# A change to a kernel

A Trainium2 kernel in raw Bass. Each change is traced through the code before it is run; then its result is given, and at the end why.

## The inputs

From the reference program:

~~~python
D_MODEL = 2048
BATCH = 1
SEQ = 256
DEPTH = 2
DEC_BATCH = 8
DEC_SEQ = 4
PAST_LEN = 2048
PAGE_SIZE = 128
SSM_WIDTH = D_MODEL // 2
ATTN_WIDTH = D_MODEL - SSM_WIDTH
SSM_CH = 16
SSM_GROUPS = SSM_WIDTH // SSM_CH
SSM_STATE = 64
DT_MIN = 1e-3
DT_MAX = 1e-1
HEAD_DIM = 128
N_HEADS = ATTN_WIDTH // HEAD_DIM
N_KV_HEADS = 2
GQA = N_HEADS // N_KV_HEADS
KV_WIDTH = N_KV_HEADS * HEAD_DIM
N_BRANCH = 3
CMP_LEN = 32
CMP_STRIDE = 16
CMP_HIDDEN = HEAD_DIM
SEL_LEN = 64
N_SEL = 16
WINDOW = 512
WIN_QBLK = 128
SEL_QBLK = 64
FORCED_SCORE = 1e4
D_FF = -(-8 * D_MODEL // (3 * 256)) * 256
NORM_EPS = 1e-6
IN_SPLITS = (SSM_WIDTH,) + tuple(SSM_WIDTH + ATTN_WIDTH + i * KV_WIDTH for i in range(7))
IN_WIDTH = SSM_WIDTH + ATTN_WIDTH + 6 * KV_WIDTH + N_HEADS * N_BRANCH
kernel_name = 'hymba_s5_nsa_decode_step'
~~~

The reference program's inputs, by name, type and shape:

~~~text
x_prompt: float32 [1, 256, 2048]
x_sample: float32 [8, 4, 2048]
cache_cmp_kv: float32 [2, 160, 128, 2, 2, 128]
cache_slc_kv: float32 [2, 160, 128, 2, 2, 128]
state_win_kv: float32 [2, 8, 512, 2, 2, 128]
state_ssm: float32 [2, 8, 64, 64, 2]
page_table: int32 [8, 16]
norm_mix: float32 [2, 2048]
w_in: float32 [2, 2048, 3608]
ssm_a_re: float32 [2, 64, 64]
ssm_a_im: float32 [2, 64, 64]
ssm_log_dt: float32 [2, 64]
ssm_b_re: float32 [2, 64, 64, 16]
ssm_b_im: float32 [2, 64, 64, 16]
ssm_c_re: float32 [2, 64, 16, 64]
ssm_c_im: float32 [2, 64, 16, 64]
ssm_d: float32 [2, 64, 16]
ssm_w_glu: float32 [2, 1024, 1024]
q_norm: float32 [2, 128]
k_norm_cmp: float32 [2, 128]
k_norm_slc: float32 [2, 128]
k_norm_win: float32 [2, 128]
cmp_w1_k: float32 [2, 4096, 128]
cmp_b1_k: float32 [2, 128]
cmp_w2_k: float32 [2, 128, 128]
cmp_w1_v: float32 [2, 4096, 128]
cmp_b1_v: float32 [2, 128]
cmp_w2_v: float32 [2, 128, 128]
norm_ssm_out: float32 [2, 1024]
norm_attn_out: float32 [2, 1024]
w_out: float32 [2, 2048, 2048]
norm_ffn: float32 [2, 2048]
w_ffn_gate: float32 [2, 2048, 5632]
w_ffn_up: float32 [2, 2048, 5632]
w_ffn_down: float32 [2, 5632, 2048]
~~~

## The kernel

This version passes the check below. Parts that the changes do not touch are left out, as marked.

~~~python
from contextlib import ExitStack
import numpy as np
import concourse.bass as bass
from concourse import mybir
F32 = mybir.dt.float32
F32R = mybir.dt.float32r
I32 = mybir.dt.int32
ALU = mybir.AluOpType
ACT = mybir.ActivationFunctionType
AXX = mybir.AxisListType.X
P = 128
L = 2
D_MODEL, SEQ, NB, NT = 2048, 256, 8, 4
SMP = NB * NT
TOK = SEQ + SMP
PAST, PAGE, NPG, WIN = 2048, 128, 16, 512
KC = D_MODEL // P
D_FF = 5632
MF = D_FF // 256
NQ, NKV, GQA, HD = 8, 2, 4, 128
SC = 8
NCMP, NCMP_P = 127, 15
NBLK, NSEL, SEL = 33, 16, 64
CH = 16
NPAIR, QP = 32, 8
# ... lines 26 to 30 left out
STEP = 2 * TOK
T_Q, T_KC, T_VC, T_KS, T_VS, T_KW, T_VW, NTILE = 8, 16, 18, 20, 22, 24, 26, 28
C_MIX, C_FFN, C_NSSM, C_NATT, C_D, C_QN, C_KS, C_KW, C_KC, C_B1, NPAR = 0, 16, 32, 40, 48, 56, 57, 58, 59, 60, 62
K_ID, K_ONE, K_DS, K_DW, K_DC, K_DCP, K_D1, K_SLR, K_SLH, K_G, K_FRC = range(11)
def constant_table():
    r = np.arange(P)
    t, s = r[:, None], np.arange(SMP)[None, :]
    b, step, g = (r % 32) // NT, r % NT, r // 32
# ... lines 39 to 50 left out
    blk = np.arange(NBLK)
# ... lines 52 to 56 left out
    return np.concatenate(parts, 1).astype(np.float32), [int(a) for a in at]
def tie_table():
    i = np.arange(NBLK)
    return np.tile((i[None, :] < i[:, None]).reshape(1, -1), (64, 1)).astype(np.float32)
# ... lines 61 to 67 stand in the diff
cache0_full cache1_full cache0_used cache1_used conv_done conv_evac hid_pre hid_ready w2_done ck_evac
ckn_sq ckn_stat ckn_var ckn_root ck_normed
q_copied ps_done ps_max p_exp p_ready pt_done pt_evac po_done po_evac
# ... lines 71 to 77 stand in the diff
def build(nc, T):
    _, at = constant_table()
# ... lines 80 to 82 left out
    S = dict(zip(SEMS, handles))
    def sb(name, shape, dt=F32):
        return stack.enter_context(nc.sbuf_tensor(name, shape, dt))
# ... lines 86 to 88 left out
    ident, ones = const(K_ID), const(K_ONE)
    XT = sb("residual", [P, KC, TOK])
    WR = sb("weight_slots", [P, 2, 16, 256])
    HC = sb("normed", [P, KC, TOK])
    PR = sb("params", [P, NPAR])
    SQ = sb("squares", [P, 2, TOK])
    NV = sb("norm_var", [P, 2, TOK])
    NR = sb("norm_rstd", [P, 2, TOK])
    PG = sb("page_numbers", [1, NB * NPG], I32)
# ... lines 98 to 105 left out
    PJ = sb("projected", [P, NTILE, TOK])
    ZB = sb("ssm_out", [P, SC, TOK])
# ... lines 108 to 111 left out
    VRF = sb("v_rows", [P, 3 * 2 * 2 * HD])
# ... lines 113 to 115 left out
    AR = sb("arena", [P, ARENA])
    PS = [stack.enter_context(nc.psum_tensor(f"banks{i}", [P, 2, 512], F32)) for i in range(4)]
    def bank(i):
        return PS[i // 2][:, i % 2, :]
# ... lines 120 to 126 left out
    s_hs, s_bn, s_cb, s_bbn, s_bbs, s_cbs, s_t1, s_t2, s_pwr, s_pwi, s_h0, s_hl, s_ca, s_c1, s_c2, s_lam = carve(
        [QP * 2 * TOK, 2048, 2048, 512, 512, 512, 1920, 1920, 512, 512, 512, 576, 256, 256, 256, 26 * 32])
    HS = s_hs.rearrange("p (j r t) -> p j r t", j=QP, r=2)
# ... lines 130 to 133 left out
    CBS = s_cbs.rearrange("p (j r x) -> p j r x", j=QP, r=2)
    PWR = s_pwr.rearrange("p (j i) -> p j i", j=NPAIR)
    PWI = s_pwi.rearrange("p (j i) -> p j i", j=NPAIR)
    H0 = s_h0.rearrange("p (j r b) -> p j r b", j=NPAIR, r=2)
    HL = s_hl.rearrange("p (j r b) -> p j r b", j=NPAIR, r=2)
    CA = s_ca.rearrange("p (j r c) -> p j r c", j=QP, r=2)
    def lam(i, n=1):
        return s_lam[:, 32 * i:32 * (i + n)]
    c_t0, c_t1, c_hid, c_hb = carve([8192, 8192, 508, 256])
    CTB = [x.rearrange("p (g h k i c) -> p g h k i c", g=NPG, h=2, k=2, i=16) for x in (c_t0, c_t1)]
    HID = [c_hid[:, 254 * i:254 * i + 254] for i in range(2)]
    ubuf = PJ[:, 0:8, :].rearrange("p a b -> p (a b)")
    zbuf = ZB[:, :, :].rearrange("p a b -> p (a b)")
    CW = 2 * NCMP
    CKP = ubuf[:, 0:CW].rearrange("p (h c) -> p h c", h=2)[:, :, 0:NCMP_P]
    CK = ubuf[:, CW:CW * (NB + 1)].rearrange("p (b h c) -> p b h c", b=NB, h=2)
# ... lines 150 to 167 left out
    SCM = a_c.rearrange("p (k s) -> p k s", k=2)
    KR = [a_ring[:, 1024 * n:1024 * n + 1024].rearrange("p (g h s) -> p g h s", g=4, h=2) for n in range(4)]
    vbufs = [(a_ring, a_qp[:, 0:1024]), (a_s, a_qp[:, 1024:2048])]
    VG = [[r[:, 1024 * n:1024 * n + 1024].rearrange("p (g h d) -> p g h d", g=4, h=2) for n in range(4)]
          + [w_.rearrange("p (g h d) -> p g h d", g=4, h=2)] for r, w_ in vbufs]
    QPF = a_qp
    QPD = a_qp.rearrange("p (k b r) -> p k b r", k=2, b=NB)
    QA = a_qa.rearrange("p (k r) -> p k r", k=2)
    PTS = a_pt.rearrange("p (n k r) -> p n k r", n=23, k=2)
    SEL3 = a_pt[0:64, 0:3267].rearrange("p (n a) -> p n a", n=3)
    PPD = a_pt[0:64, 3267:3399]
    SCR = a_pt[0:64, 3400:3433]
# ... lines 180 to 183 left out
    full = [S["slot0_full"], S["slot1_full"]]
    used = [S["slot0_used"], S["slot1_used"]]
# ... lines 186 to 188 left out
    with nc.Block() as block:
        @block.sync
        def _(sp):
# ... lines 192 to 202 left out
        def _(dve):
            dve.memset(AR[:, 0:1024], 0.0).then_inc(S["zero_set"], 1)
    nc.all_engine_barrier(sems_to_clear=range(handles[0].num, handles[-1].num + 1))
    with nc.Fori(0, L) as lay:
        with nc.Block() as block:
            def pages(eng, name, ring, n, i, free, count, sem):
                first = 0 if eng is nc.sync else 2
                p = [eng.value_load(PG[0:1, bass.ds(i + first + g, 1)], min_val=0, max_val=159) for g in range(2)]
                eng.wait_ge(free, count)
                for g in range(2):
# ... lines 213 to 225 stand in the diff
                    if n >= 2 or not isinstance(later, int):
                        sp.wait_ge(used[n % 2], n // 2 + later)
                    sp.dma_start(dst, src).then_inc(full[n % 2], 16)
# ... lines 229 to 232 left out
                def stream(name, first, count, k=16, peel=0, skip=0):
                    for i in range(peel):
                        slot_load(first + i, 0, slot(i, k), row(name, lay * count + i))
                    with sp.Fori(peel // 2 + skip, count // 2) as i:
                        for s in range(2):
                            if first < J_OUT:
                                sp.wait_ge(used[s], first // 2 + i)
# ... lines 240 to 267 left out
                sp.wait_ge(used[1], J_OUT // 2)
                sp.dma_start(slot(1), row("w_out", lay * 8 + 1)).then_inc(full[1], 16)
# ... lines 270 to 274 left out
            def _(pool):
                def row(name, i):
                    return T[name][bass.ds(i, 1)].rearrange("a p x -> p (a x)")
                pool.dma_start(PR[:, :], row("params", lay)).then_inc(S["params_in"], 16)
                pool.dma_start(lam(0, 3), row("lam", lay)).then_inc(S["ssm_in"], 16)
                pool.dma_start(s_bn, row("ssm_b", lay)).then_inc(S["ssm_in"], 16)
                pool.dma_start(s_cb, row("ssm_c", lay)).then_inc(S["ssm_in"], 16)
                pool.dma_start(s_h0, row("ssm_h0", lay)).then_inc(S["ssm_in"], 16)
# ... lines 283 to 288 stand in the diff
                        .then_inc(S["state_kept"], 2)
                pool.wait_ge(S["state_kept"], 8)
                pool.dma_start(row("ssm_last", lay), s_hl).then_inc(S["states_out"], 16)
                pool.wait_ge(S["qk_normed"], 6)
# ... lines 293 to 297 left out
                pool.wait_ge(S["scan_done"], 4)
                with pool.Fori(0, NB // 2) as b2:
                    for h in range(2):
                        with pool.Fori(0, NPG) as g:
                            pool.wait_ge(S[f"cache{h}_used"], b2 + 1)
                            page = pool.value_load(PG[0:1, bass.ds(b2 * 2 * NPG + h * NPG + g, 1)], min_val=0, max_val=159)
# ... lines 304 to 307 left out
                pool.dma_start(SEL3[:, 2, :], T["ties"]).then_inc(S["tie_in"], 16)
# ... lines 309 to 316 left out
                with pool.Fori(0, NB // 2) as i:
                    for hb in range(2):
                        values(pool, i, hb, "more")
                for n in range(8):
                    pool.wait_ge(S["x_hi"], n + 1)
                    c = slice(4 * (n % 4), 4 * (n % 4) + 4)
# ... lines 323 to 329 stand in the diff
                for c in range(count):
                    if c >= 2:
                        act.wait_ge(S[n + "_stat"], c - 1)
                    act.activation(SQ[:, c % 2, :], src(c), ACT.Square).then_inc(S[n + "_sq"], 1)
            def norm_sum(pe, n, count, dst):
                for c in range(count):
                    pe.wait_ge(S[n + "_sq"], c + 1)
                    pe.matmul(dst, ones, SQ[:, c % 2, :], start=c == 0, stop=c == count - 1).then_inc(S[n + "_stat"], 1)
            def norm_root(act, n, k, v, r):
                act.wait_ge(S[n + "_var"], k)
                act.activation(r, v, ACT.Sqrt).then_inc(S[n + "_root"], 1)
            def norm_var(dve, n, k, stat, v, width):
                dve.wait_ge(S[n + "_stat"], k)
                dve.tensor_scalar(v, stat, 1.0 / width, EPS, ALU.mult, ALU.add).then_inc(S[n + "_var"], 1)
            def norm_recip(dve, n, k, v, r, t):
                dve.wait_ge(S[n + "_root"], k)
                dve.reciprocal(r, r)
                dve.drain()
                dve.tensor_tensor(t, r, r, ALU.mult)
                dve.drain()
                dve.scalar_tensor_tensor(out=t, in0=t, scalar=-0.5, in1=v, op0=ALU.mult, op1=ALU.mult)
                dve.drain()
                dve.scalar_tensor_tensor(out=r, in0=t, scalar=1.5, in1=r, op0=ALU.add, op1=ALU.mult)
                dve.drain()
            def norm_all(dve, n, src, dst, gain, count, stat=4):
                norm_var(dve, n, count, bank(stat)[:, 0:TOK], NV[:, 0, :], count * P)
                norm_recip(dve, n, 1, NV[:, 0, :], NR[:, 0, :], NV[:, 1, :])
# ... lines 357 to 362 stand in the diff
            def _(pe):
                for n, v in (("cache0_used", 1), ("cache1_used", 1), ("ps_done", 2), ("pt_done", 2)):
                    pe.drain().then_inc(S[n], v)
                norm_sum(pe, "mix", KC, bank(4)[:, 0:TOK])
                def products(s, wait, rhs, banks_, k=16, start=True, stop=True, first=0):
                    pe.wait_ge(full[s], wait)
                    for m in range(2):
                        for c in range(k):
                            mm = pe.matmul(banks_[:, m, 0:TOK], WR[:, s, c, 128 * m:128 * m + 128], rhs(first + c),
                                           start=start and c == 0, stop=stop and c == k - 1)
                    mm.then_inc(used[s], 1)
# ... lines 374 to 380 left out
                def turn_b(n):
                    pe.wait_ge(S["bbar_ready"], n)
                    for r in range(2):
                        for t in range(2):
                            mm = pe.transpose(bank(4)[:, 256 * r + 128 * t:256 * r + 128 * t + 128],
                                              BBN[:, r, 4 * t:4 * t + 4, :].rearrange("p j x -> p (j x)"), ident)
                    mm.then_inc(S["bbar_turned"], 1)
                def bu(q, n):
                    pe.wait_ge(S["bbar_evac"], n)
                    for j in range(QP):
                        o = 32 * (j % 4)
                        for r in range(2):
                            k = 2 * j + r
                            pe.wait_ge(S["bu_evac"], q * 16 + k + 1)
                            pe.matmul(bank(6 + k % 2)[:, 0:TOK], BBS[o:o + 32, r, j // 4, :],
                                      NV[o:o + 32, j // 4, :],
# ... lines 397 to 402 stand in the diff
                        o = 32 * (j % 4)
                        for r in range(2):
                            mm = pe.matmul(PS[2][o:o + 32, j // 4, 0:TOK], CBS[:, j, r, :], HS[:, j, r, :],
                                           start=r == 0, stop=r == 1, tile_position=(0, o))
                    mm.then_inc(S["y_done"], 1)
# ... lines 408 to 418 left out
                with pe.Fori(0, 2) as i:
                    for s in range(2):
                        pe.wait_ge(S["proj_evac"], 2 * i + s + 11)
                        products(s, 96 + 16 * i, hc, PS[s])
                pe.wait_ge(S["gate_w_in"], 16)
                pe.wait_ge(S["proj_evac"], 16)
                for c in range(KC):
# ... lines 426 to 441 stand in the diff
                    for i, tile in enumerate([T_VS, T_VS + 1, T_VW, T_VW + 1]):
# ... lines 443 to 454 stand in the diff
                    pe.wait_ge(full[k], 16 * (J_W1 // 2 + 1))
                W1 = [WR[:, k, :, :].rearrange("p a b -> p (a b)").rearrange("p (l h) -> p l h", h=HD) for k in range(2)]
                for k in range(2):
                    for l in range(32):
                        mm = pe.matmul(bank(k)[:, 0:2 * NCMP_P], W1[k][:, l, :],
                                       PJ[:, T_KC + 2 * k:T_KC + 2 * k + 2, l:l + 16 * (NCMP_P - 1) + 1:16],
                                       start=l == 0, stop=l == 31)
                    mm.then_inc(S["conv_done"], 1)
                def second(k, item):
                    pe.wait_ge(S["hid_ready"], 2 * item + k + 1)
                    pe.wait_ge(S["ck_evac"], 2 * item + k + 1)
                    if k == 0:
                        mm = pe.matmul(bank(2)[:, 0:CW], W2[:, 0, :], HID[0], start=True, stop=True)
                    else:
                        for h in range(2):
                            mm = pe.matmul(bank(3)[0:NCMP, 128 * h:128 * h + 128], HID[1][:, NCMP * h:NCMP * h + NCMP],
# ... lines 471 to 476 left out
                with pe.Fori(0, NB // 2) as b2:
                    for hb in range(2):
                        item = 2 * b2 + hb
                        pe.wait_ge(S[f"cache{hb}_full"], b2 * 256 + 256)
                        for k in range(2):
                            pe.wait_ge(S["conv_evac"], 2 * item + k + 1)
                            for half in range(2):
                                for i in range(16):
                                    mm = pe.matmul(bank(k)[:, 256 * half:256 * half + 256]
# ... lines 486 to 582 left out
                for n in range(12):
                    if n >= 6:
                        pe.wait_ge(S["st_evac"], n - 5)
                    for m, (src, x, w) in enumerate(blocks[2 * n:2 * n + 2]):
                        for k in range(NKV):
                            mm = pe.transpose(bank(banks_[n % 6])[0:w, 256 * m + 128 * k:256 * m + 128 * k + 128],
# ... lines 589 to 594 stand in the diff
                    pe.matmul(o, VR[0:SMP, 2, 1, k, :], PTS[0:SMP, 21, k, :], start=False, stop=False, skip_group_check=True)
                    for b in range(NB):
# ... lines 597 to 621 stand in the diff
                    pe.wait_ge(S["wl_ready"], u + hf + 1)
                    w = len(outs) * P
                    for m, out in enumerate(outs):
                        if more is not None:
                            more(m)
                        for c in range(k):
                            col = slice(c * w + P * m, c * w + P * m + P)
                            for i, (wt, x) in enumerate(((WH, XH), (WH, XL), (WL, XH))):
                                mm = pe.matmul(out, wt[:, hf, col], x[:, rhs + c, :], start=begin and c == 0 and i == 0,
                                               stop=hf == 1 and c == k - 1 and i == 2, skip_group_check=True)
                    mm.then_inc(S["split_used"], 1)
# ... lines 633 to 658 left out
            def _(act):
# ... lines 660 to 683 left out
                def c_slot(q):
# ... lines 685 to 694 left out
                with act.Fori(0, 3) as q:
                    b_slot(q + 1)
                    for s in range(2):
                        act.wait_ge(used[s], q + 3)
# ... lines 699 to 703 left out
                with act.Fori(0, 2) as i:
                    for s in range(2):
                        act.wait_ge(used[s], i + 6)
# ... lines 707 to 725 stand in the diff
                                   bias=PR[:, C_B1 + k:C_B1 + k + 1]).then_inc(S["hid_ready"], 1)
                def squares(item):
                    act.wait_ge(S["ck_evac"], 2 * item + 3)
                    act.activation(SQ[:, 0, 0:CW], ubuf[:, bass.ds(item * CW, CW)], ACT.Square).then_inc(S["ckn_sq"], 1)
# ... lines 730 to 742 left out
                with act.Fori(0, NQ // 2) as i:
# ... lines 744 to 748 left out
                    for j, h in enumerate(HEADS):
                        act.wait_ge(S["pt_done"], 2 * i + j + 3)
                        act.activation(h.pt[:, 0:4, :].rearrange("p n s -> p (n s)"), bank(6), ACT.Copy)
# ... lines 752 to 757 stand in the diff
                        act.activation(v[:, k, :], v[:, k, :], ACT.Exp, bias=SM[:, 54 + 2 * i + k:55 + 2 * i + k],
                                       accum_out=SM[:, 58 + 2 * i + k:59 + 2 * i + k])
                act.drain().then_inc(S["sw_exp"], 1)
                widths = [P] * 16 + [SMP] + [P] * 4 + [SMP] + [NCMP]
                for n in range(12):
                    act.wait_ge(S["st_done"], n + 1)
                    w = widths[2 * n:2 * n + 2]
                    src = bank([0, 1, 4, 5, 6, 7][n % 6])
                    if len(set(w)) == 1:
                        act.activation(PTS[0:w[0], 2 * n:2 * n + len(w), :, :].rearrange("p n k r -> p (n k r)"),
                                       src[0:w[0], 0:256 * len(w)], ACT.Copy)
                    else:
                        for m in range(2):
# ... lines 771 to 779 stand in the diff
                act.wait_ge(S["an_stat"], SC)
                def high(s, full_, u, hidden_=None):
                    for hf in range(2):
                        if hf == 0:
                            act.wait_ge(full[s], full_)
# ... lines 785 to 789 left out
                def high_x(n, sem, count):
                    act.wait_ge(S[sem], count)
                    c = slice(4 * (n % 4), 4 * (n % 4) + 4)
                    act.activation(XH[:, c, :], HC[:, c, :], ACT.Copy).then_inc(S["x_hi"], 1)
# ... lines 794 to 832 left out
            def _(dve):
                def tt(out, a, b, op):
                    return dve.tensor_tensor(out, a, b, op)
# ... lines 836 to 894 left out
                def cmul(outr, outi, ar, ai, br, bi, t1, t2):
                    tt(t1, ar, br, ALU.mult)
                    tt(t2, ai, bi, ALU.mult)
                    dve.drain()
                    tt(outr, t1, t2, ALU.subtract)
                    dve.drain()
                    tt(t1, ar, bi, ALU.mult)
                    tt(t2, ai, br, ALU.mult)
                    dve.drain()
                    tt(outi, t1, t2, ALU.add)
                    dve.drain()
                dve.tensor_copy(PWR[:, :, 0], AR_)
                dve.tensor_copy(PWI[:, :, 0], AI_)
                dve.drain()
                for k in (1, 2, 4, 8):
                    tr = s_t1[:, 0:32 * k].rearrange("p (j i) -> p j i", i=k)
# ... lines 911 to 919 stand in the diff
                    sl = bass.ds(q * QP, QP)
                    b_ = [BN[:, r, sl, :] for r in range(2)]
                    cr, ci = (v[:, sl].unsqueeze(2).to_broadcast([P, QP, 32]) for v in (CR, CI))
# ... lines 923 to 976 stand in the diff
                        dve.scalar_tensor_tensor(out=ZB[:, bass.ds(2 * q + t, 1), :].rearrange("p a t -> p (a t)"),
                                                 in0=PJ[:, bass.ds(2 * q + t, 1), :].rearrange("p a t -> p (a t)"),
                                                 scalar=PR[:, bass.ds(C_D + 2 * q + t, 1)],
                                                 in1=PS[2][:, t, 0:TOK], op0=ALU.mult, op1=ALU.add)
                    dve.drain().then_inc(S["y_evac"], 1)
                bbar(0, None)
# ... lines 983 to 1001 stand in the diff
                        dve.wait_ge(S["vt_done"], 3)
                    dve.tensor_copy(VRF[0:n, 512 * t:512 * t + 512], bank([1, 6, 7][t])[0:n, :])
                    dve.tensor_copy(GR[0:n, t, :], bank(0)[0:n, 32 * t:32 * t + 24])
                    dve.drain().then_inc(S["vr_ready"], 1)
                for g in range(GQA):
# ... lines 1007 to 1017 stand in the diff
                    if isinstance(item, int):
                        dve.tensor_copy(hid[:, :, 0:NCMP_P], bank(k)[:, 0:2 * NCMP_P].rearrange("p (h c) -> p h c", h=2))
# ... lines 1020 to 1198 left out
                dve.drain()
                for i, v in enumerate((SS, SW)):
# ... lines 1201 to 1212 stand in the diff
                    tt(WL[:, hf, :], WR[:, s, 8 * hf:8 * hf + 8, :].rearrange("p a b -> p (a b)"), WH[:, hf, :].bitcast(F32), ALU.subtract)
                    if hidden_ is not None:
                        tt(XL[:, 2 * hf:2 * hf + 2, :], HT[:, bass.ds(hidden_ + 2 * hf, 2), :],
                           XH[:, 2 * hf:2 * hf + 2, :].bitcast(F32), ALU.subtract)
# ... lines 1217 to 1222 left out
                def out_add(j, s):
                    dve.wait_ge(S["split_used"], 2 * j + 4)
                    v = XT[:, bass.ds(2 * j, 2), :]
                    tt(v, PS[s][:, :, 0:TOK], v, ALU.add).then_inc(S["out_evac"], 1)
# ... lines 1227 to 1326 left out
OUTS = {"y": (P, KC, TOK), "kv_new": (L, P, 12 * TOK), "win_kept": (L, NB, WIN - NT, 512),
# ... lines 1328 to 1333 left out
    T = {n: nc.dram_tensor(f"in_{n}", a.shape, mybir.dt.from_np(a.dtype), kind="ExternalInput").ap()
         for n, a in arrays.items()}
# ... lines 1336 to 1348 left out
    return tuple(np.ascontiguousarray(o) for o in out)
~~~

## The check

Each version is built for the chip and then run in the instruction-level simulator with its race detector on. The run must end, and the outputs must be finite and agree with the reference within bounds. A version can fail by a data race, a semaphore race, a deadlock, NaN or inf, wrong values, a read of memory that it has not written, or a refusal by the build. The simulator fills memory that was never written with NaN and refuses most reads of bytes that still belong to an earlier tile.

## Change 1, to the kernel above

~~~diff
--- before.py
+++ after.py
@@ -61,7 +61,7 @@
 SEMS = """consts_in x_in pages_in zero_set zero_out
 params_in ssm_in gate_w_in w2_in slot0_full slot1_full slot0_used slot1_used slot0_freed slot1_freed wh_ready wl_ready split_used x_hi x_lo
 mix_sq mix_stat mix_var mix_root mix_normed
-lam_dt lam_xr lam_mag lam_sin bbar_ready bbar_turned bbar_evac c_slot bu_done bu_evac scan_done
+lam_dt lam_xr lam_mag lam_sin bbar_ready bbar_turned bbar_evac c_slot bu_done bu_evac scan_done pool_scanned
 state_kept y_done y_evac z_ready proj_evac gates_done gates_sig states_out
 gated_step glu_done glu_sig glu_evac
 qk_sq qk_stat qk_var qk_root qk_normed kv_out vt_done vr_ready qgain
@@ -71,7 +71,7 @@
 qpad_ready cs_done cs_ready c_max c_exp c_prob gsum_done tie_in ranked gates_rows
 kring0_more kring1_more kring2_more kring3_more kring0_full kring1_full kring2_full kring3_full kring_free kgroup_done kgroup_evac fresh_done fresh_evac
 sw_max sw_exp sw_ready st_done st_evac
-vbuf0_more vbuf1_more vbuf0_full vbuf1_full vwin0_full vwin1_full vring_free so_done so_evac
+vbuf0_more vbuf1_more vbuf0_full vbuf1_full vbuf0_rest vbuf1_rest vwin0_full vwin1_full vring_free so_done so_evac
 sn_sq sn_stat sn_var sn_root sn_normed an_sq an_stat an_var an_root an_normed
 out_step out_evac fn_sq fn_stat fn_var fn_root fn_normed
 gu_done silu_ready gu_evac down_done down_evac win_copied x_out y_out""".split()
@@ -213,13 +213,69 @@
                     at_ = 1024 * n + (first + g) * 256
                     eng.dma_start(ring[:, at_:at_ + 256],
                                   T[name][bass.ds(lay * 160 + p[g], 1)].rearrange("a p x -> p (a x)")).then_inc(sem, 16)
-            def values(eng, i, hb, half):
+            def values(eng, i, hb, part):
                 b = 2 * i + hb
-                for n in range(4):
-                    if n == 0:
-                        eng.wait_ge(*((S["st_done"], 12) if hb else (S["kring_free"], 44)))
-                    pages(eng, "cache_slc_v", vbufs[hb][0], n, b * NPG + n * 4, S["vring_free"], b * 5 + n + 1,
-                          S[f"vbuf{hb}_{half}"])
+                mine = range(("full", "more", "rest").index(part), NPG, 3)
+                p = [eng.value_load(PG[0:1, bass.ds(b * NPG + x, 1)], min_val=0, max_val=159) for x in mine]
+                eng.wait_ge(*((S["st_done"], 12) if hb else (S["kring_free"], 44)))
+                for x, page in zip(mine, p):
+                    eng.wait_ge(S["vring_free"], b * 5 + x // 4 + 1)
+                    eng.dma_start(vbufs[hb][0][:, 256 * x:256 * x + 256],
+                                  T["cache_slc_v"][bass.ds(lay * 160 + page, 1)].rearrange("a p x -> p (a x)"))\
+                        .then_inc(S[f"vbuf{hb}_{part}"], 16)
+            def swapped(v):
+                a = [list(x) for x in v.ap]
+                step, n = a[2]
+                return bass.AP(v.tensor, v.offset + step, [a[0], a[1], [-step, n]] + a[3:])
+            ARQ, AIQ = s_lam[:, 0:8], s_lam[:, 8:24].rearrange("p (j r) -> p j r", r=2)
+            CHUNK_POWERS = [(PWR[:, :, 15], PWI[:, :, 15])] + [(lam(20 + 2 * i), lam(21 + 2 * i)) for i in range(3)]
+            POOL_PAIRS = 2
+            def scan(eng, q, j0, j1):
+                J = j1 - j0
+                js = slice(j0, j1)
+                sl = bass.ds(q * QP + j0, J)
+                hs, ca, arq, aiq = HS[:, js], CA[:, js], ARQ[:, js], AIQ[:, js]
+                def tt(out, a, b, op):
+                    return eng.tensor_tensor(out, a, b, op)
+                def coef(pr, pi):
+                    eng.tensor_copy(arq, pr[:, sl])
+                    eng.tensor_copy(aiq[:, :, 1], pi[:, sl])
+                    eng.tensor_scalar(aiq[:, :, 0], pi[:, sl], -1.0, None, ALU.mult)
+                    eng.drain()
+                def advance(prev, cur, n):
+                    t1, t2 = (v[:, 32 * j0:32 * j0 + J * 2 * n].rearrange("p (j r c) -> p j r c", j=J, r=2) for v in (s_c1, s_c2))
+                    tt(t1, prev, arq.unsqueeze(2).unsqueeze(3).to_broadcast([P, J, 2, n]), ALU.mult)
+                    tt(t2, swapped(prev), aiq.unsqueeze(3).to_broadcast([P, J, 2, n]), ALU.mult)
+                    eng.drain()
+                    tt(cur, cur, t1, ALU.add)
+                    eng.drain()
+                    tt(cur, cur, t2, ALU.add)
+                    eng.drain()
+                coef(PWR[:, :, 0], PWI[:, :, 0])
+                eng.tensor_copy(ca[:, :, :, 0:NB], H0[:, sl, :, :])
+                eng.drain()
+                advance(ca[:, :, :, 0:NB], hs[:, :, :, SEQ:TOK:NT], NB)
+                for i in range(1, NT):
+                    advance(hs[:, :, :, SEQ + i - 1:TOK:NT], hs[:, :, :, SEQ + i:TOK:NT], NB)
+                for i in range(1, CH):
+                    advance(hs[:, :, :, i - 1:SEQ:CH], hs[:, :, :, i:SEQ:CH], CH)
+                eng.tensor_copy(ca, hs[:, :, :, CH - 1:SEQ:CH])
+                for i, d in enumerate((1, 2, 4, 8)):
+                    coef(*CHUNK_POWERS[i])
+                    advance(ca[:, :, :, 0:CH - d], ca[:, :, :, d:CH], CH - d)
+                for r in range(2):
+                    t1, t2 = (v[:, 240 * j0:240 * j1].rearrange("p (j c i) -> p j c i", j=J, c=CH - 1) for v in (s_t1, s_t2))
+                    pr, pi = (v[:, sl, :].unsqueeze(2).to_broadcast([P, J, CH - 1, CH]) for v in (PWR, PWI))
+                    own = ca[:, :, r, 0:CH - 1].unsqueeze(3).to_broadcast([P, J, CH - 1, CH])
+                    other = ca[:, :, 1 - r, 0:CH - 1].unsqueeze(3).to_broadcast([P, J, CH - 1, CH])
+                    tt(t1, pr, own, ALU.mult)
+                    tt(t2, pi, other, ALU.mult)
+                    eng.drain()
+                    tt(t1, t1, t2, ALU.add if r else ALU.subtract)
+                    eng.drain()
+                    h = hs[:, :, r, CH:SEQ].rearrange("p j (c i) -> p j c i", i=CH)
+                    tt(h, h, t1, ALU.add)
+                    eng.drain()
             @block.sync
             def _(sp):
                 def slot_load(n, later, dst, src):
@@ -283,6 +339,9 @@
                 pool.dma_start(VRF[:, 0:KC * 24], row("w_gates", lay)).then_inc(S["gate_w_in"], 16)
                 pool.dma_start(W2[:, :, :].rearrange("p k d -> p (k d)"), row("cmp_w2", lay)).then_inc(S["w2_in"], 16)
                 with pool.Fori(0, 4) as q:
+                    pool.wait_ge(S["bu_evac"], 16 * q + 18)
+                    scan(pool, q, QP - POOL_PAIRS, QP)
+                    pool.drain().then_inc(S["pool_scanned"], 1)
                     pool.wait_ge(S["scan_done"], q + 1)
                     pool.tensor_copy(HL[:, bass.ds(q * QP, QP), :, 0:1], HS[:, :, :, SEQ - 1:SEQ])
                     pool.tensor_copy(HL[:, bass.ds(q * QP, QP), :, 1:9], HS[:, :, :, SEQ + NT - 1:TOK:NT])\
@@ -323,7 +382,7 @@
                     pool.tensor_tensor(XL[:, c, :], HC[:, c, :], XH[:, c, :].bitcast(F32), ALU.subtract).then_inc(S["x_lo"], 1)
                 for n, v in [("params_in", 16), ("ssm_in", 64), ("gate_w_in", 16), ("w2_in", 16), ("states_out", 16),
                              ("kv_out", 16), ("tie_in", 16), ("cache0_full", 1024), ("cache1_full", 1024)] \
-                        + [(f"kring{i}_more", 256) for i in range(4)] + [(f"vbuf{i}_more", 512) for i in range(2)]:
+                        + [(f"kring{i}_more", 256) for i in range(4)] + [(f"vbuf{i}_more", 320) for i in range(2)]:
                     pool.wait_ge(S[n], v)
                 pool.dma_reset(range(handles[0].num, handles[-1].num + 1))
             def norm_squares(act, n, src, count, before=None):
@@ -357,6 +416,9 @@
                 for c in range(count):
                     dve.scalar_tensor_tensor(out=dst(c), in0=src(c), scalar=PR[:, gain + c:gain + c + 1],
                                              in1=NR[:, 0, :], op0=ALU.mult, op1=ALU.mult).then_inc(S[n + "_normed"], 1)
+            def qk_set(n):
+                return (SQ, NV, NR) if n % 2 == 0 else tuple(HC[:, SC + 2 * i:SC + 2 * i + 2, :] for i in range(3))
+            SIG = [VRF[:, STEP * i:STEP * i + STEP].rearrange("p (m t) -> p m t", m=2) for i in range(2)]
             QK = [T_Q, T_Q + 2, T_Q + 4, T_Q + 6, T_KS, T_KW]
             QKG = [C_QN] * 4 + [C_KS, C_KW]
             @block.tensor
@@ -397,6 +459,7 @@
                                       start=True, stop=True).then_inc(S["bu_done"], 1)
                 def y_out(n, b_read):
                     pe.wait_ge(S["scan_done"], n)
+                    pe.wait_ge(S["pool_scanned"], n)
                     pe.wait_ge(S["c_slot"], n)
                     pe.wait_ge(S["bbar_evac"], b_read)
                     for j in range(QP):
@@ -426,16 +489,27 @@
                     mm = pe.matmul(bank(0)[0:24, 0:TOK], WG[:, c, :], HC[:, c, :], start=c == 0, stop=c == KC - 1)
                 mm.then_inc(S["gates_done"], 1)
                 y_out(4, 4)
+                def qk_stat(n):
+                    pe.wait_ge(S["qk_sq"], n + 1)
+                    if n >= 2:
+                        pe.wait_ge(S["qk_var"], n - 1)
+                    for m in range(2):
+                        mm = pe.matmul(PS[2 + n % 2][:, m, 0:TOK], ones, qk_set(n)[0][:, m, :], start=True, stop=True)
+                    mm.then_inc(S["qk_stat"], 1)
+                pe.wait_ge(S["bu_evac"], 66)
                 pe.wait_ge(S["y_evac"], 5)
-                for n in range(6):
-                    pe.wait_ge(S["qk_sq"], n + 1)
-                    if n:
-                        pe.wait_ge(S["qk_var"], n)
-                    for m in range(2):
-                        mm = pe.matmul(PS[2][:, m, 0:TOK], ones, SQ[:, m, :], start=True, stop=True)
-                    mm.then_inc(S["qk_stat"], 1)
                 pe.wait_ge(S["gates_sig"], 1)
-                pe.wait_ge(S["bu_evac"], 66)
+                for n in range(2):
+                    qk_stat(n)
+                pe.wait_ge(S["z_ready"], 1)
+                for n in range(4):
+                    pe.wait_ge(S["glu_evac"], n + 1)
+                    products(n % 2, 128 + 16 * (n // 2), lambda c: ZB[:, c, :], PS[n % 2], k=8)
+                    if n < 2:
+                        qk_stat(2 * n + 2)
+                        qk_stat(2 * n + 3)
+                pe.wait_ge(S["qk_var"], 6)
+                pe.wait_ge(S["glu_evac"], 6)
                 for t in range(3):
                     n = P if t < 2 else SMP
                     b_ = bank([1, 6, 7][t])
@@ -443,12 +517,7 @@
                         pe.transpose(b_[0:n, 128 * i:128 * i + 128], PJ[:, tile, P * t:P * t + n], ident)
                     pe.transpose(bank(0)[0:n, 32 * t:32 * t + 24], GT[0:24, P * t:P * t + n], ident[0:24, 0:24])\
                         .then_inc(S["vt_done"], 1)
-                pe.wait_ge(S["z_ready"], 1)
                 pe.wait_ge(S["vr_ready"], 3)
-                with pe.Fori(0, 2) as i:
-                    for s in range(2):
-                        pe.wait_ge(S["glu_evac"], 2 * i + s + 1)
-                        products(s, 128 + 16 * i, lambda c: ZB[:, c, :], PS[s], k=8)
                 pe.wait_ge(S["glu_evac"], 6)
                 pe.wait_ge(S["w2_in"], 16)
                 for k in range(2):
@@ -589,6 +658,7 @@
                                               src[:, k, P * x:P * x + w], ident)
                     mm.then_inc(S["st_done"], 1)
                 pe.wait_ge(S["st_evac"], 12)
+                norm_sum(pe, "sn", SC, bank(4)[:, 0:TOK])
                 for k in range(NKV):
                     o = PS[1][:, k, 0:P]
                     pe.matmul(o, VR[0:SMP, 2, 0, k, :], PTS[0:SMP, 16, k, :], start=True, stop=False, skip_group_check=True)
@@ -597,25 +667,23 @@
                         pe.matmul(o.rearrange("p (g r) -> p g r", g=GQA)[:, :, NT * b:NT * b + NT], CV[0:NCMP, b, k, :],
                                   PTS[0:NCMP, 22, k, :].rearrange("p (g r) -> p g r", g=GQA)[:, :, NT * b:NT * b + NT],
                                   start=False, stop=False, skip_group_check=True)
-                with pe.Fori(0, NB // 2) as i:
-                    for hb in range(2):
-                        b = 2 * i + hb
-                        for n in range(5):
-                            if n == 0:
-                                for half in ("full", "more"):
-                                    pe.wait_ge(S[f"vbuf{hb}_{half}"], i * 128 + 128)
-                            if n == 4:
-                                pe.wait_ge(S[f"vwin{hb}_full"], i * 16 + 16)
-                            for g in range(4):
-                                blk = 4 * n + g if n < 4 else 17 + g
-                                for k in range(NKV):
-                                    mm = pe.matmul(PS[1][:, k, 0:P].rearrange("p (g r) -> p g r", g=GQA)[:, :, bass.ds(b * NT, NT)],
-                                                   VG[hb][n][:, g, k, :],
-                                                   PTS[:, blk, k, :].rearrange("p (g r) -> p g r", g=GQA)[:, :, bass.ds(b * NT, NT)],
-                                                   start=False, stop=False, skip_group_check=True)
-                            mm.then_inc(S["vring_free"], 1)
+                for b in range(NB):
+                    i, hb = divmod(b, 2)
+                    for n in range(5):
+                        if n == 0:
+                            for part, c in (("full", 96), ("more", 80), ("rest", 80)):
+                                pe.wait_ge(S[f"vbuf{hb}_{part}"], i * c + c)
+                        if n == 4:
+                            pe.wait_ge(S[f"vwin{hb}_full"], i * 16 + 16)
+                        for g in range(4):
+                            blk = 4 * n + g if n < 4 else 17 + g
+                            for k in range(NKV):
+                                mm = pe.matmul(PS[1][:, k, 0:P].rearrange("p (g r) -> p g r", g=GQA)[:, :, NT * b:NT * b + NT],
+                                               VG[hb][n][:, g, k, :],
+                                               PTS[:, blk, k, :].rearrange("p (g r) -> p g r", g=GQA)[:, :, NT * b:NT * b + NT],
+                                               start=False, stop=b == NB - 1 and n == 4 and g == 3, skip_group_check=True)
+                        mm.then_inc(S["vring_free"], 1)
                 pe.drain().then_inc(S["so_done"], 1)
-                norm_sum(pe, "sn", SC, bank(4)[:, 0:TOK])
                 norm_sum(pe, "an", SC, bank(5)[:, 0:TOK])
                 pe.wait_ge(S["x_lo"], 4)
                 def half(u, hf, outs, k, rhs, begin, more=None):
@@ -707,19 +775,28 @@
                         evac(PJ[:, bass.ds(4 * i + 20 + 2 * s, 2), :], PS[s][:, :, 0:TOK], "proj_evac")
                 act.wait_ge(S["gates_done"], 1)
                 act.activation(GT[:, :], bank(0)[0:24, 0:TOK], ACT.Sigmoid).then_inc(S["gates_sig"], 1)
+                for n in range(2):
+                    act.activation(qk_set(n)[0][:, :, :], PJ[:, QK[n]:QK[n] + 2, :], ACT.Square).then_inc(S["qk_sq"], 1)
                 act.wait_ge(S["y_evac"], 5)
                 act.activation(ZB[:, :, :], ZB[:, :, :], ACT.Gelu_apprx_tanh).then_inc(S["z_ready"], 1)
-                for n, tile in enumerate(QK):
-                    if n:
-                        act.wait_ge(S["qk_normed"], n)
-                    act.activation(SQ[:, :, :], PJ[:, tile:tile + 2, :], ACT.Square).then_inc(S["qk_sq"], 1)
-                    norm_root(act, "qk", n + 1, NV[:, :, :], NR[:, :, :])
-                act.wait_ge(S["qk_normed"], 6)
-                with act.Fori(0, 2) as i:
-                    for s in range(2):
-                        act.wait_ge(used[s], i + 8)
-                        act.wait_ge(S["glu_evac"], 2 * i + s + 1)
-                        act.activation((NV, NR)[s][:, :, :], PS[s][:, :, 0:TOK], ACT.Sigmoid).then_inc(S["glu_sig"], 1)
+                def qk_square(n):
+                    act.activation(qk_set(n)[0][:, :, :], PJ[:, QK[n]:QK[n] + 2, :], ACT.Square).then_inc(S["qk_sq"], 1)
+                def qk_root(n):
+                    norm_root(act, "qk", n + 1, qk_set(n)[1][:, :, :], qk_set(n)[2][:, :, :])
+                def glu_gate(n):
+                    act.wait_ge(used[n % 2], 8 + n // 2)
+                    act.activation(SIG[n % 2], PS[n % 2][:, :, 0:TOK], ACT.Sigmoid).then_inc(S["glu_sig"], 1)
+                qk_root(0)
+                qk_root(1)
+                for n in range(2):
+                    qk_square(2 * n + 2)
+                    qk_square(2 * n + 3)
+                    glu_gate(n)
+                    qk_root(2 * n + 2)
+                    qk_root(2 * n + 3)
+                for n in range(2, 4):
+                    act.wait_ge(S["glu_evac"], n + 1)
+                    glu_gate(n)
                 def hidden(k, n):
                     act.wait_ge(S["hid_pre"], n)
                     act.activation(HID[k], HID[k], ACT.Gelu_apprx_tanh,
@@ -752,6 +829,7 @@
                         act.activation(h.pt[:, 4:6, :].rearrange("p n s -> p (n s)"), bank(7)[:, 0:256], ACT.Copy)
                         act.activation(h.ptc, bank(7)[0:NCMP_P, 256:512], ACT.Copy)
                         act.drain().then_inc(S["pt_evac"], 1)
+                values(act, 0, 0, "rest")
                 act.wait_ge(S["sw_max"], 1)
                 for k in range(NKV):
                     for i, v in enumerate((SS, SW)):
@@ -771,9 +849,13 @@
                             act.activation(PTS[0:w[m], 2 * n + m, :, :].rearrange("p k r -> p (k r)"),
                                            src[0:w[m], 256 * m:256 * m + 256], ACT.Copy)
                     act.drain().then_inc(S["st_evac"], 1)
+                values(act, 0, 1, "rest")
                 norm_squares(act, "sn", lambda c: HC[:, c, :], SC)
                 norm_root(act, "sn", 1, NV[:, 0, :], NR[:, 0, :])
                 act.wait_ge(S["sn_stat"], SC)
+                with act.Fori(1, NB // 2) as i:
+                    for hb in range(2):
+                        values(act, i, hb, "rest")
                 act.wait_ge(S["so_evac"], 2)
                 norm_squares(act, "an", lambda c: HC[:, SC + c, :], SC)
                 norm_root(act, "an", 1, NV[:, 0, :], NR[:, 0, :])
@@ -911,9 +993,8 @@
                     ti = s_t2[:, 0:32 * k].rearrange("p (j i) -> p j i", i=k)
                     cmul(PWR[:, :, k:2 * k], PWI[:, :, k:2 * k], PWR[:, :, 0:k], PWI[:, :, 0:k],
                          PWR[:, :, k - 1:k].to_broadcast([P, NPAIR, k]), PWI[:, :, k - 1:k].to_broadcast([P, NPAIR, k]), tr, ti)
-                AP_ = [(PWR[:, :, 15], PWI[:, :, 15])] + [(lam(20 + 2 * i), lam(21 + 2 * i)) for i in range(3)]
                 for i in range(3):
-                    cmul(*AP_[i + 1], *AP_[i], *AP_[i], T1, T2)
+                    cmul(*CHUNK_POWERS[i + 1], *CHUNK_POWERS[i], *CHUNK_POWERS[i], T1, T2)
                 def bbar(q, n):
                     if n is not None:
                         dve.wait_ge(S["bbar_turned"], n)
@@ -923,54 +1004,6 @@
                     t1, t2 = (v.rearrange("p (j x) -> p j x", j=QP) for v in (s_c1, s_c2))
                     cmul(BBN[:, 0], BBN[:, 1], cr, ci, b_[0], b_[1], t1, t2)
                     dve.drain().then_inc(S["bbar_ready"], 1)
-                def swapped(v):
-                    a = [list(x) for x in v.ap]
-                    step, n = a[2]
-                    return bass.AP(v.tensor, v.offset + step, [a[0], a[1], [-step, n]] + a[3:])
-                ARQ, AIQ = s_lam[:, 0:8], s_lam[:, 8:24].rearrange("p (j r) -> p j r", r=2)
-                def scan(q):
-                    sl = bass.ds(q * QP, QP)
-                    def coef(pr, pi):
-                        dve.tensor_copy(ARQ, pr[:, sl])
-                        dve.tensor_copy(AIQ[:, :, 1], pi[:, sl])
-                        dve.tensor_scalar(AIQ[:, :, 0], pi[:, sl], -1.0, None, ALU.mult)
-                        dve.drain()
-                    def advance(prev, cur, n):
-                        t1 = s_c1[:, 0:QP * 2 * n].rearrange("p (j r c) -> p j r c", j=QP, r=2)
-                        t2 = s_c2[:, 0:QP * 2 * n].rearrange("p (j r c) -> p j r c", j=QP, r=2)
-                        tt(t1, prev, ARQ.unsqueeze(2).unsqueeze(3).to_broadcast([P, QP, 2, n]), ALU.mult)
-                        tt(t2, swapped(prev), AIQ.unsqueeze(3).to_broadcast([P, QP, 2, n]), ALU.mult)
-                        dve.drain()
-                        tt(cur, cur, t1, ALU.add)
-                        dve.drain()
-                        tt(cur, cur, t2, ALU.add)
-                        dve.drain()
-                    coef(PWR[:, :, 0], PWI[:, :, 0])
-                    dve.tensor_copy(CA[:, :, :, 0:NB], H0[:, sl, :, :])
-                    dve.drain()
-                    advance(CA[:, :, :, 0:NB], HS[:, :, :, SEQ:TOK:NT], NB)
-                    for i in range(1, NT):
-                        advance(HS[:, :, :, SEQ + i - 1:TOK:NT], HS[:, :, :, SEQ + i:TOK:NT], NB)
-                    for i in range(1, CH):
-                        advance(HS[:, :, :, i - 1:SEQ:CH], HS[:, :, :, i:SEQ:CH], CH)
-                    dve.tensor_copy(CA, HS[:, :, :, CH - 1:SEQ:CH])
-                    for i, d in enumerate((1, 2, 4, 8)):
-                        coef(*AP_[i])
-                        advance(CA[:, :, :, 0:CH - d], CA[:, :, :, d:CH], CH - d)
-                    for r in range(2):
-                        t1, t2 = (v.rearrange("p (j c i) -> p j c i", j=QP, c=CH - 1) for v in (s_t1, s_t2))
-                        pr, pi = (v[:, sl, :].unsqueeze(2).to_broadcast([P, QP, CH - 1, CH]) for v in (PWR, PWI))
-                        own = CA[:, :, r, 0:CH - 1].unsqueeze(3).to_broadcast([P, QP, CH - 1, CH])
-                        other = CA[:, :, 1 - r, 0:CH - 1].unsqueeze(3).to_broadcast([P, QP, CH - 1, CH])
-                        tt(t1, pr, own, ALU.mult)
-                        tt(t2, pi, other, ALU.mult)
-                        dve.drain()
-                        tt(t1, t1, t2, ALU.add if r else ALU.subtract)
-                        dve.drain()
-                        h = HS[:, :, r, CH:SEQ].rearrange("p j (c i) -> p j c i", i=CH)
-                        tt(h, h, t1, ALU.add)
-                        dve.drain()
-                    dve.drain().then_inc(S["scan_done"], 1)
                 def y_evac(q, n):
                     dve.wait_ge(S["y_done"], n)
                     for t in range(2):
@@ -983,19 +1016,39 @@
                 with dve.Fori(0, 3) as q:
                     bbar(q + 1, q + 1)
                     dve.wait_ge(S["bu_evac"], 16 * q + 18)
-                    scan(q)
+                    scan(dve, q, 0, QP - POOL_PAIRS)
+                    dve.drain().then_inc(S["scan_done"], 1)
                     y_evac(q, q + 1)
                 dve.wait_ge(S["bu_evac"], 66)
-                scan(3)
+                scan(dve, 3, 0, QP - POOL_PAIRS)
+                dve.drain().then_inc(S["scan_done"], 1)
                 dve.wait_ge(S["proj_evac"], 16)
                 y_evac(3, 4)
-                for n, tile in enumerate(QK):
-                    norm_var(dve, "qk", n + 1, PS[2][:, :, 0:TOK], NV[:, :, :], HD)
-                    norm_recip(dve, "qk", n + 1, NV[:, :, :], NR[:, :, :], SQ[:, :, :])
+                def qk_var(n):
+                    norm_var(dve, "qk", n + 1, PS[2 + n % 2][:, :, 0:TOK], qk_set(n)[1][:, :, :], HD)
+                def qk_norm(n):
+                    _, v, r = qk_set(n)
+                    tile = QK[n]
+                    norm_recip(dve, "qk", n + 1, v[:, :, :], r[:, :, :], HC[:, SC + 6:SC + 8, :])
                     dve.scalar_tensor_tensor(out=PJ[:, tile:tile + 2, :], in0=PJ[:, tile:tile + 2, :],
-                                             scalar=PR[:, QKG[n]:QKG[n] + 1], in1=NR[:, :, :],
+                                             scalar=PR[:, QKG[n]:QKG[n] + 1], in1=r[:, :, :],
                                              op0=ALU.mult, op1=ALU.mult)
                     dve.drain().then_inc(S["qk_normed"], 1)
+                def glu(n):
+                    dve.wait_ge(S["glu_sig"], n + 1)
+                    tt(HC[:, 2 * n:2 * n + 2, :], ZB[:, 2 * n:2 * n + 2, :], SIG[n % 2], ALU.mult).then_inc(S["glu_evac"], 1)
+                qk_var(0)
+                qk_var(1)
+                for n in range(2):
+                    qk_norm(2 * n)
+                    qk_norm(2 * n + 1)
+                    qk_var(2 * n + 2)
+                    qk_var(2 * n + 3)
+                    glu(n)
+                qk_norm(4)
+                glu(2)
+                qk_norm(5)
+                glu(3)
                 for t in range(3):
                     n = P if t < 2 else SMP
                     if t == 0:
@@ -1007,11 +1060,6 @@
                     for k in range(NKV):
                         at_ = 3 * (GQA * k + g)
                         dve.tensor_copy(GS[32 * g:32 * g + 32, k, :], GR[0:SMP, 2, at_:at_ + 3])
-                with dve.Fori(0, 2) as i:
-                    for s in range(2):
-                        dve.wait_ge(S["glu_sig"], 2 * i + s + 1)
-                        tt(HC[:, bass.ds(4 * i + 2 * s, 2), :], ZB[:, bass.ds(4 * i + 2 * s, 2), :], (NV, NR)[s][:, :, :], ALU.mult)\
-                            .then_inc(S["glu_evac"], 1)
                 def pre(k, item):
                     dve.wait_ge(S["conv_done"], 2 * item + k + 1)
                     hid = HID[k].rearrange("p (h c) -> p h c", h=2)
@@ -1201,12 +1249,12 @@
                     for k in range(NKV):
                         dve.tensor_scalar(v[:, k, :], v[:, k, :], f[:, 2 * i + k:2 * i + k + 1], None, ALU.mult)
                     dve.drain().then_inc(S["sw_ready"], 1)
+                norm_all(dve, "sn", lambda c: HC[:, c, :], lambda c: HC[:, c, :], C_NSSM, SC)
+                dve.drain()
                 dve.wait_ge(S["so_done"], 1)
                 for k in range(NKV):
                     dve.tensor_copy(HC[:, SC + GQA * k:SC + GQA * k + GQA, SEQ:TOK],
                                     PS[1][:, k, 0:P].rearrange("p (g r) -> p g r", g=GQA)).then_inc(S["so_evac"], 1)
-                norm_all(dve, "sn", lambda c: HC[:, c, :], lambda c: HC[:, c, :], C_NSSM, SC)
-                dve.drain()
                 norm_all(dve, "an", lambda c: HC[:, SC + c, :], lambda c: HC[:, SC + c, :], C_NATT, SC, stat=5)
                 def low_half(s, u, hf, hidden_=None):
                     dve.wait_ge(S["wh_ready"], u + hf + 1)
~~~

### Trace

1. The hunks, in the diff's order.
- SEMS gains `pool_scanned`, `vbuf0_rest` and `vbuf1_rest`.
- `values` splits 16 V pages over three issuers, page x going to part x mod 3. `scan(eng, q, j0, j1)` moves to common scope and works on `HS`, `CA`, `ARQ`, `AIQ`, `s_c1`, `s_c2`, `s_t1`, `s_t2`.
- Pool runs pairs 6 and 7 of each quarter. Its final `vbuf_more` wait becomes 320.
- `qk_set` alternates `SQ/NV/NR` with `HC[8:14]`. `SIG` lives in `VRF`.
- PE: `y_out` also waits `pool_scanned`. qk statistics alternate PS[2] and PS[3], and mix with the GLU products. V transposes come after them.
- PE: the sn sum moves before the values products, which are unrolled over 8 batches.
- ACT: squares, roots and sigmoids interleave, and ACT issues the "rest" pages.
- DVE: `CHUNK_POWERS` replaces `AP_`. DVE scans pairs 0 to 5. qk and glu interleave, and the sn norm goes before `so_done`.

2. V page counts. "full" holds x = 0,3,...,15, which is 6 pages or 96. "more" holds 1,4,...,13 and "rest" holds 2,5,...,14, 5 pages or 80 each. PE waits `i * c + c`. At i=0 that is 96/80/80, and at i=3 it is 384/320/320. Four rounds of 80 give 320, equal to Pool's final wait. The page's wait `b * 5 + x // 4 + 1` keeps the old group number, with x=15 in group 3. Can a later round fill an earlier count? Round i+1 for a buffer waits for PE's `vring_free` from the round before, which follows PE's waits on the full counts. This closes.

3. Does ACT's new DMA work block it? `values(act, 0, 0, "rest")` needs `kring_free` 44, before ACT waits `sw_max`. Whether anything on ACT after this point feeds the K groups is in left-out lines, but the maximum needs all scores anyway. `values(act, 0, 1, "rest")` follows all 12 ACT evacuations, so `st_done` 12 is already met. The rounds i=1..3 come after `act.wait_ge(S["sn_stat"], SC)`. PE runs that sum before the values products, and DVE no longer puts `so_done` ahead of the sn norm. PE's batches 0 and 1 need only DMAs already issued. No cycle.

4. qk sets. Square 1 writes `HC[8:10]`. The last hc reader is the gate product. ACT waits `gates_done` 1 before it, and PE finishes in order. DVE's `NV` write needs bu(3) to be done: DVE waits `bu_evac` 66 earlier. PS[3] is banks 6 and 7, which bu used, and `pe.wait_ge(S["bu_evac"], 66)` now precedes the statistics.
First trip: squares 0,1; stats 1,2; vars 1,2; roots 1,2. Square 2 rewrites `SQ` after root 0 waited `qk_var` 1, which waited `qk_stat` 1. Stat 2 waits `qk_var` 1, so its PSUM is free. Var 2 overwrites `NV` after norm 0 on DVE. Last trip: stats 4,5 need sq 5,6, which follow root 3, which needs var 4. Closed.

5. GLU. The end wait of 6 for four increments implies `glu_evac` starts at 2. PE waits 1, 2, 3, 4, so n=2 needs `glu(0)`. `SIG[0]` is rewritten at n=2 after `glu_evac` 3, again `glu(0)`. `SIG` takes 1152 of 1536 columns and overwrites the gate weights only after `gates_done`. The V transposes wait `qk_var` 6 and `glu_evac` 6, freeing banks 0, 1, 6 and 7. DVE writes `VRF` after its own last `glu`. The removed ACT wait on `qk_normed` 6 is replaced by `hid_pre`, which DVE raises after all norms. Closed.

6. sn move. Bank 4 is last a transpose target, and `st_evac` 12 frees it. The values products use banks 2 and 3. an squares still wait `so_evac` 2. `NV` and `NR` pass between norms in DVE order, with the an root waiting `an_var`. Closed.

7. Pool scan operands: all in SBUF, so the PSUM ban is not met. The slices: `ca[6:8]`, `ARQ` 6:8, `AIQ` columns 20:24, `s_t1` 1440:1920, scratch `s_c1` 192:256. Against DVE's scan of pairs 0..5 (`s_c1` 0:192, `s_t1` 0:1440) everything is disjoint. `H0` and the powers are ready, since bu(0) rests on `bbar_ready`, which DVE raised after them. The HL copy waits `scan_done` and follows Pool's own drain. y_out waits both counts.

8. Is the scratch disjoint from every other DVE user? bbar says `t1, t2 = (v.rearrange("p (j x) -> p j x", j=QP) for v in (s_c1, s_c2))`, all 256 columns, and its cmul writes and reads them. DVE's order at q=0 is: bbar(1) after `bbar_turned` 1, then wait `bu_evac` 18, then its scan. Pool's order is: wait `bu_evac` 18, then `scan(pool, 0, 6, 8)`, whose first advance writes `s_c1` and `s_c2` columns 192:224, and later ones up to 256.
Before the change both users sat on DVE, in program order with drains.

9. Does `bu_evac` 18 imply that bbar(1) ended? It counts evacuations of bu(0). bu(0) waits `bbar_evac` for the first quarter, produced from turn 1 of bbar(0). bbar(1) starts at `bbar_turned` 1, the same point from which evacuation and bu(0) start. So the two chains fork there. The only printed way back is PE's `turn_b` waiting `bbar_ready` 2, if PE issues it before bu(0). The PE loop (lines 408 to 418) is left out. ACT's loop starts with `b_slot(q + 1)`, which overwrites the BBS operands that bu(q) reads, and this fits bu(q) before the next turn. No printed wait orders the pair. Middle trip q=1: bbar(2) against Pool scan(1) after `bu_evac` 34, the same fork. q=2: bbar(3), the same. At q=3 DVE has no bbar, so no conflict.

10. The other direction: bbar(q+2) against Pool's scan(q). DVE passes `y_evac`, whose `y_done` follows `pool_scanned`. That one is ordered.

11. Weighing. Counts, banks and the interleaved qk and glu chains hold. The one open access is Pool's scratch at `s_c1`/`s_c2` 192:256 against DVE's bbar of the next quarter, whose only common event is the fork at the first turn. bbar is short, so values would probably come out right, but the race detector judges the missing order. The forecast is a data race, with doubt from the hidden PE order.

Verdict before the run: it fails with a data race (chance of passing: 33 in 100).

### Result

The version failed with a data race.

~~~text
RaceCondition: Single-core race (core 0)
WRITE(arena) without proper synchronization with prior op READ(arena) which is DVE instruction #106, but this WRITE is only synchronized with DVE instructions through #100.
Prior Instruction I-6675 : DVE TensorTensor out=[dt.float32@arena_set+8960:[[17800, 128], [1, 256]]] in=[dt.float32@arena_set+16448:[[17800, 128], [1, 256]], dt.float32@arena_set+16704:[[17800, 128], [1, 256]]] op=AluOpType.add 
Current Instruction I-1160 :  PL TensorTensor out=[dt.float32@arena_set+16640:[[17800, 128], [1, 32]]] in=[dt.float32@arena_set+16384:[[17800, 128], [16, 4], [1, 8]], dt.float32@arena_set+16966:[[17800, 128], [1, 2], [0, 2], [0, 8]]] op=AluOpType.mult 
~~~

## Trying a fix

Step 9 found it. DVE #106 is the closing add of the next quarter's bbar, reading s_c1 (16448) and s_c2 (16704). The Pool write at 16640 is s_c1 column 192, in scan's first advance. Moving bbar's scratch to columns 0:256 of s_t1 and s_t2, outside Pool's 1440:1920, separates them.

~~~diff
--- before.py
+++ after.py
@@ -1002,5 +1002,5 @@
                     b_ = [BN[:, r, sl, :] for r in range(2)]
                     cr, ci = (v[:, sl].unsqueeze(2).to_broadcast([P, QP, 32]) for v in (CR, CI))
-                    t1, t2 = (v.rearrange("p (j x) -> p j x", j=QP) for v in (s_c1, s_c2))
+                    t1, t2 = (v[:, 0:256].rearrange("p (j x) -> p j x", j=QP) for v in (s_t1, s_t2))
                     cmul(BBN[:, 0], BBN[:, 1], cr, ci, b_[0], b_[1], t1, t2)
                     dve.drain().then_inc(S["bbar_ready"], 1)
~~~

The printed users of s_t1 and s_t2 columns 0:256 are all on DVE: the power products, bbar and the DVE part of scan, each separated by drains. Pool starts at 240 * 6 = 1440, so no wait is needed and no count or space total changes. A hidden user of those columns is unlikely. The larger risk is a second race, in the interleaved qk and GLU chains or the V pages, that the first stop concealed. Chance of passing: 77 in 100.

The patched version passed the check.

The run confirms that the race is gone once `bbar` uses `s_t1` and `s_t2`, and that no second fault hid behind it in the check; the patched version was not run on a chip. The patch cures the fault and gives up neither overlap nor any part of the change. Pool could instead wait for `bbar_ready` q+2 in the first three quarters, at the price of that overlap; at q=3 the count stops at 4. That no left-out line uses those columns was a guess.

## Why change 1 failed

The rule that decides is that two engines that access the same bytes need an order between them when at least one of them writes. The Trainium skill's overview of the architecture calls unsynchronised concurrent access to the same memory a real hazard. Before the change both users of the scratch were on DVE, where queue order and drains kept them apart.

A result on the chip could be wrong: Pool could overwrite products before DVE adds them. Whether its timing does so is not run.

The trace in hindsight. The forecast was right, by the right cause. Steps 7, 8 and 9 decided it, and they hold. Step 9 left open whether `turn_b` in the left-out lines 408 to 418 orders the pair; the result settles that it does not for the reported pair. Step 3 also rested partly on left-out ACT lines, and step 9 on the unprinted body of `b_slot`. The patched version keeps the split V pages, the reordered qk and GLU chains and the sn move, so the check raised nothing on them.

To carry over. When part of a loop moves to another engine, list every other user of its scratch, including prefetch work for the next trip, and either give the engines separate scratch or check that each conflicting pair of accesses is ordered, in both directions.
